# A change to a kernel

A Trainium2 kernel in raw Bass. Each change is traced through the code before it is run; then its result is given, and at the end why.

## The inputs

From the reference program:

~~~python
D_MODEL = 1024
BATCH = 1
SEQ = 256
DEPTH = 2
GRID_W = 64
CTX_LEN = 256
N_MIXERS = 2
HEAD_DIM = 64
DA_HEADS = D_MODEL // (2 * HEAD_DIM)
NA_HEADS = D_MODEL // HEAD_DIM
NA_WIN_ROWS = 8
NA_WIN_COLS = 16
D_FF = ((8 * D_MODEL + 3 * 256 - 1) // (3 * 256)) * 256
ROPE_THETA = 10000.0
Q_BLOCK = 128
EPS = 1e-6
DEPTH_2 = 1
D_CONV = D_MODEL
CONV_WIDTH = 3
MLA_HEADS = 8
QK_NOPE = 128
QK_ROPE = 64
V_HEAD = 128
Q_LORA = 256
KV_LORA = 128
MEM_LEN = 256
MEM_HEADS = 4
MEM_HEAD_DIM = D_MODEL // MEM_HEADS
N_EXPERTS = 16
EXPERT_FF = 1024
CAPACITY_FACTOR = 2
IN_COLS = 3 * D_CONV + Q_LORA + KV_LORA + QK_ROPE + 2 * D_MODEL
_drawn_inputs = setup_inputs
def setup_inputs(seed=0):
    out = dict(first_inputs(seed))
    for name, value in second_inputs(seed + 1).items():
        if name != "x":
            out[name + "_2"] = value
    return out
def setup_inputs(seed=0):
    import zlib
    import numpy as np
    out = dict(_drawn_inputs(seed))
    spreads = {}
    factors = {'norm_mix': 2.88,
     'da_lambda_q1': 4.303,
     'da_lambda_k1': 8.0,
     'da_subln': 3.575,
     'na_rpb': 8.0,
     'norm_mix_g_2': 2.962,
     'conv_b_2': 5.307,
     'q_norm_g_2': 8.0,
     'kv_norm_g_2': 8.0,
     'b_gate_2': 5.979,
     'norm_mem_g_2': 8.0,
     'norm_memkv_g_2': 8.0,
     'norm_moe_g_2': 3.894,
     'norm_final_g_2': 2.828}
    for name, (base, spread) in spreads.items():
        noise = np.random.default_rng([zlib.crc32(name.encode()), seed]).standard_normal(out[name].shape)
        drawn = base * np.exp(spread * noise) if base else spread * noise
        out[name] = __import__('jax').numpy.asarray(drawn.astype(out[name].dtype))
    for name, factor in factors.items():
        out[name] = (out[name] * factor).astype(out[name].dtype)
    return out
~~~

## The kernel

This version passes the check below. Parts that the changes do not touch are left out, as marked.

~~~python
from contextlib import ExitStack
import numpy as np
import concourse.bass as bass
from concourse import mybir
F32 = mybir.dt.float32
I32 = mybir.dt.int32
U32 = mybir.dt.uint32
ALU = mybir.AluOpType
ACT = mybir.ActivationFunctionType
AX = mybir.AxisListType
P = 128
D = 1024
# ... lines 13 to 27 left out
NE = 16
# ... lines 29 to 43 left out
_CONST = [("ident", 128), ("ones", 128), ("rot_a", 128), ("rot_b", 128), ("cos", LAT), ("sin", LAT),
          ("mask", GRID_W), ("inv", 3 * 32), ("token", 2), ("halves", 2), ("groups", NE)]
# ... lines 46 to 113 left out
class Steps:
    def __init__(self, eng, sem):
        self.eng, self.sem, self.n = eng, sem, 0
    def link(self, ins):
        self.n += 1
        ins.then_inc(self.sem, 1)
        self.eng.wait_ge(self.sem, self.n)
def diffusion_moe_kernel(nc, t, out):
    st = plan()
    ctx = ExitStack()
    with ctx:
        def sb(name, shape, dt=F32):
            return ctx.enter_context(nc.sbuf_tensor(name, shape, dt))
        def sem(name):
            return ctx.enter_context(nc.semaphore(name))
# ... lines 129 to 146 left out
        ps = ctx.enter_context(nc.psum_tensor("ps", [P, 8, 512], F32))
        def const(name):
            a, b = CONST[name]
            return cst[:, a:b]
# ... lines 151 to 153 left out
        ident, ones = const("ident"), const("ones")
        thirty = sb("thirty", [P, 1])
        lat = slice(CTX, TOK)
# ... lines 157 to 173 left out
        memv = aux[:, 10240:12288].rearrange("p (k d) -> p k d", k=2)
        x2 = xn[:, :, 0:LAT]
        h2 = hT[:, :, lat]
        memT = big[:, 0:KC * LAT].rearrange("p (k t) -> p k t", k=KC)
        memG = big[:, KC * LAT:2 * KC * LAT].rearrange("p (k t) -> p k t", k=KC)
        sq_heads = aux[:, 0:KC * TOK].rearrange("p (k t) -> p k t", k=KC)
        E = work[:, 0:3072].rearrange("p (b c n) -> p b c n", b=3, c=2)
        PT = work[:, 3072:5120].rearrange("p (b n) -> p b n", b=4)
        anm = small[:, 100:104]
        asum, arec = small[:, 104:108], small[:, 108:112]
        early = [big[:, j * UNIT:(j + 1) * UNIT] for j in range(12)]
        early += [aux[:, 7168 + j * UNIT:7168 + (j + 1) * UNIT] for j in range(EARLY - len(early))]
        flat = ring[:, :, :].rearrange("p s n -> p (s n)")
        expert_ring = [flat[:, j * UNIT:(j + 1) * UNIT] for j in range(SLOTS * WIDE // UNIT)]
        expert_ring += [work[:, 5120:5120 + UNIT]]
        assert len(expert_ring) == EXPERT_SLOTS
        hs = aux[:, 0:2048].rearrange("p (s d) -> p s d", s=2)
        sel = aux[:, 2048:3072].rearrange("p (s n) -> p s n", s=2)
        gsel = aux[:, 3072:5120].rearrange("p (s e h n) -> p s e h n", s=2, e=NE, h=2)
        aff = aux[:, 5120:5152].rearrange("p (s e) -> p s e", s=2)
        affT = aux[0:NE, 5152:5408]
        top = aux[0:NE, 5408:5440]
        topi = aux[0:NE, 5440:5472].bitcast(U32)
        topf = aux[0:NE, 5472:5504]
        spread = aux[0:NE, 5504:6528].rearrange("p (a n) -> p a n", a=2)
        own = aux[0:NE, 6528:7040]
        grow = aux[:, 3072:4096]
        otok = aux[:, 0:2048].rearrange("p (q d) -> p q d", q=2)
        xe = aux[:, 11264:11776].rearrange("p (k n) -> p k n", k=KC)
        xg = xn
        gT = work[:, 0:2048].rearrange("p (g t) -> p g t", g=NE // 2)
        gx = work[:, 2048:2560].rearrange("p (h t) -> p h t", h=2)
        sg, hp = work[:, 2560:3072], work[:, 3072:3584]
        hTe = work[:, 3584:4096].rearrange("p (c n) -> p c n", c=4)
        ye = work[:, 4096:4608]
        s_small = sem("small_inputs_loaded")
        s_x = sem("tokens_loaded")
        s_early = sem("early_units_landed")
        s_tab = sem("second_tables_loaded")
        s_bias = sem("rpb_loaded")
        s_copies = sem("rpb_copied")
        s_biasm = sem("bias_masked")
        s_mem = sem("mem_loaded")
        s_land = [sem(f"unit_landed_{i}") for i in range(SLOTS)]
        s_eland = [sem(f"expert_unit_landed_{i}") for i in range(EXPERT_SLOTS)]
        s_used = sem("unit_used")
        s_chunk = sem("chunk_computed")
        s_freeA = sem("chunk_read_by_scalar")
        s_freeD = sem("chunk_read_by_vector")
        s_grow = sem("final_weight_loaded")
        s_acopy = sem("group_sums_in_sbuf")
        s_part = sem("group_sums")
        s_scond = sem("silu_of_cond")
        s_gain = sem("gains")
        s_lamin = sem("lambda_sums")
        s_lamex = sem("lambda_exps")
        s_sqA = sem("squares_by_scalar")
        s_stat = sem("mean_squares")
        s_diag = sem("rstd_diagonals")
        s_bc = sem("rstd_broadcast")
        s_nD = sem("normed_by_vector")
        s_nA = sem("shifted_by_scalar")
        s_scores = sem("scores")
        s_max = sem("score_max")
        s_exp = sem("exps")
        s_prob = sem("probs")
        s_pt = sem("probs_transposed")
        s_ptsb = sem("probs_transposed_in_sbuf")
        s_pv = sem("heads_out")
        s_osb = sem("heads_out_in_sbuf")
        s_rope = sem("rotated")
# ... lines 245 to 250 stand in the diff
        s_moeD = sem("moe_vector")
        s_moeA = sem("moe_scalar")
        s_sg = sem("expert_silu")
        s_he = sem("expert_hidden")
        s_xe = sem("expert_tokens")
        s_gx = sem("expert_gates_staged")
        s_hturn = sem("expert_hidden_turned")
        s_hT = sem("expert_hidden_turned_in_sbuf")
        s_ye = sem("expert_out_in_sbuf")
        s_scat = sem("expert_out_scattered")
        s_half = sem("expert_out_scattered_to_first_tokens")
        s_ssq = sem("output_squares")
        s_res = sem("output_rows")
        s_out = sem("output_stored")
        c_dve = sem("vector_steps")
        norms = [
            ("nmem", memT, memG, KC, LAT, "memkv", 0, None),
            ("n0", hT[:, :, :], xn[:, :, :], KC, TOK, "mix0", 0, 0),
            ("sub", xn[:, :, :], xn[:, :, :], KC, TOK, "subln", 2, None),
            ("n1", hT[:, :, :], xn[:, :, :], KC, TOK, "ffn0", 0, 1),
            ("n2", hT[:, :, :], xn[:, :, :], KC, TOK, "mix1", 0, 2),
            ("n3", h2, x2, KC, LAT, "ffn1", 0, 3),
            ("nfm", h2, x2, KC, TOK, "final", 0, None),
            ("nq", u[:, 24:26, :], u[:, 24:26, :], 2, LAT, "qn", 1, None),
            ("nkv", u[:, 26:27, :], u[:, 26:27, :], 1, LAT, "kvn", 2, None),
            ("nq2", h2, x2, KC, LAT, "mem", 0, None),
            ("nmoe", h2, x2, KC, LAT, "moe", 0, None),
        ]
        NORM, nd, na = {}, 0, 0
        for n, (name, src, dst, nk, T, g, inv, m) in enumerate(norms):
            NORM[name] = dict(n=n, src=src, dst=dst, nk=nk, T=T, g=g, inv=inv, m=m, n0=nd, a0=na)
            nd += nk
            na += nk if m is not None else 0
            NORM[name].update(nd=nd, na=na)
        MODS = [(0, 0), (0, 3), (1, 0), (1, 3)]
        def da_jobs():
            for h in range(8):
                for q in (0, 2, 1, 3):
                    n = CTX if q < 2 else TOK
                    yield dict(
                        n=n, da=True,
                        scores=[[(qk[64 * c:64 * c + 64, h, q * P:q * P + P], qk[64 * c:64 * c + 64, 8 + h, 0:n], 0, n)]
                                for c in range(2)],
                        groups=[[(None, k) for k in range(n // P)]],
                        pv=[[(0, P, q * P, vv[:, k, h * P:h * P + P], k * P, P, k == 0, k == n // P - 1)
                             for k in range(n // P)]],
                        first=q == 0, evac=xn[:, h, :] if q == 3 else None, out=(0, P, TOK))
        def na_jobs():
            for h in range(HEADS):
                o, c = 64 * (h % 2), h // 2
                yield dict(
                    n=TOK, da=False,
                    scores=[[(qk[o:o + 64, c, CTX + p * P:CTX + p * P + P], qk[o:o + 64, 8 + c, :], 0, TOK),
                             (ident, bias[:, p, h, :], CTX, LAT)] for p in range(2)],
                    groups=[[(p, 2 * g + k) for k in range(2) for p in range(2)] for g in range(2)],
                    pv=[[(o, 64, 0, vv[:, 2 * g + k, h * 64:h * 64 + 64], k * 256, 256, g + k == 0, g + k == 2)
                         for k in range(2)] for g in range(2)],
                    first=h % 2 == 0, evac=xn[:, c, 0:LAT] if h % 2 else None, out=(0, P, LAT))
        def mla_jobs():
            for h in range(MLA_H):
                o = 64 * (h % 2)
                yield dict(
                    n=LAT, da=False,
                    scores=[[(mq[:, h, p * P:p * P + P], mk[:, h, :], 0, LAT),
                             (mq[o:o + 64, 8 + h // 2, p * P:p * P + P], u[o:o + 64, 43, :], 0, LAT)]
                            for p in range(2)],
                    groups=[[(p, k) for k in range(2) for p in range(2)]],
                    pv=[[(0, P, 0, mv[:, k, h * P:h * P + P], k * 256, 256, k == 0, k == 1) for k in range(2)]],
                    first=True, evac=x2[:, h, :], out=(0, P, LAT))
        def mem_jobs():
            for h in range(MEM_H):
# ... lines 322 to 344 left out
        def _(sp):
# ... lines 346 to 383 left out
            def pair_units(i, base, pair, parts):
                for part, name in enumerate(parts):
                    for j in range(16):
# ... lines 387 to 390 left out
                        sp.dma_start(expert_ring[slot],
                                     t[name][i * 16 + (16 * pair + KC * (j % 2) + j // 2)])\
# ... lines 393 to 401 left out
        def _(pool):
# ... lines 403 to 420 left out
            pool.tensor_tensor(bm, bm, const("mask").unsqueeze(1).to_broadcast([P, P, GRID_W]),
# ... lines 422 to 429 left out
        def _(pe):
# ... lines 431 to 527 left out
            def norm_sums(name):
                N = NORM[name]
                nk = N["nk"]
                inv = const("inv")[:, 32 * N["inv"]:32 * N["inv"] + 32]
                for k in range(nk):
                    o = 32 * (k % 4)
                    pe.wait_ge(s_sqA, N["n0"] + k + 1)
# ... lines 535 to 540 left out
            def norm_stat(name, src=stats):
                N = NORM[name]
# ... lines 543 to 571 left out
            def norm_bc(name):
                N = NORM[name]
# ... lines 574 to 624 left out
            def rotate(c, pair, rot):
                if c >= 4:
                    pe.wait_ge(s_ropeD, c - 3)
                for n, a in enumerate(pair):
# ... lines 629 to 639 left out
            rows(st["memk"], lambda k: memG[:, k, :], LAT, ready=(s_nD, NORM["nmem"]["n0"] + 1),
                 between=norm_steps("nmem"))
            tokens(st["memva"], lambda k, q: memG[:, k, q * P:(q + 1) * P], 2,
                   lambda c: norm_sums("n0") if c == 0 else None)
            ada_turn(0, 0)
            norm_stat("n0", stats2[:, 0, :])
            tokens(st["memvb"], lambda k, q: memG[:, k, q * P:(q + 1) * P], 2,
                   lambda c: norm_bc("n0") if c == 0 else None)
            rows(st["q0"], lambda k: xn[:, k, :], TOK, ready=(s_nA, NORM["n0"]["a0"] + 1))
            rows(st["k0"], lambda k: xn[:, k, :], TOK)
            ada_turn(0, 1)
            def rotate_two(c):
                if c == 0:
                    pe.wait_ge(s_freeA, st["k0"].a1)
                rotate(c, [qk[:, 2 * c, lat], qk[:, 2 * c + 1, lat]], const("rot_a"))
# ... lines 655 to 660 left out
            rows(st["wo0"], lambda k: xn[:, k, :], TOK, ready=(s_nD, NORM["sub"]["n0"] + 1))
# ... lines 662 to 677 left out
            rows(st["win"], lambda k: x2[:, k, :], LAT, ready=(s_nD, NORM["nfm"]["n0"] + 1))
# ... lines 679 to 681 left out
                        norm_sums(name)
                    elif c == 6 * n + 3:
                        norm_stat(name)
                    elif c == 6 * n + 5:
                        norm_bc(name)
            rows(st["wing"], lambda k: x2[:, k, :], LAT, between=small_norms)
            rows(st["winr"], lambda k: x2[:, k, :], LAT)
            pe.wait_ge(s_nD, NORM["nkv"]["nd"])
            small_rows = [("uq", 4, 2, lambda k: u[:, 24 + k, :]), ("uk", 8, 1, lambda k: u[:, 26, :])]
            for name, mper, nk, rhs in small_rows:
                s = st[name]
                for c in range(s.chunks):
                    j = c // mper
                    if c % mper == 0:
                        landed(s.u0, 0, j)
                    bank_free(s, 0, c)
                    for k in range(nk):
                        n = (c % mper) * nk + k
                        mm = pe.matmul(ps[:, bank(s, c), 0:LAT], ring[:, slot(s.u0, j), n * P:(n + 1) * P], rhs(k),
                                       start=k == 0, stop=k == nk - 1)
                    computed(s, c, mm)
            for c, pair in enumerate(([mq[:, 8, :], mq[:, 9, :]], [mq[:, 10, :], mq[:, 11, :]], [u[:, 43, :]])):
                rotate(8 + c, pair, const("rot_b"))
            s = st["uv"]
            landed(s.u0, 0, 0)
            for c in range(4):
                bank_free(s, 0, c)
                computed(s, c, pe.matmul(ps[:, bank(s, c), 0:512], u[:, 26, (c // 2) * P:(c // 2 + 1) * P],
                                         ring[:, slot(s.u0, 0), (c % 2) * 512:(c % 2 + 1) * 512], start=True,
                                         stop=True))
            all_read(st["uv"])
            pe.wait_ge(s_ropeD, 11)
            attention("mla")
            heads_read("mla")
            pe.wait_ge(s_conv, 1)
            rows(st["conv"], lambda k: u[:, 8 + k, :], LAT)
            rows(st["mla"], lambda k: x2[:, k, :], LAT)
            pe.wait_ge(s_freeD, st["mla"].d1)
            rows(st["mix"], lambda k: u[:, 16 + k, :], LAT)
            rows(st["memq"], lambda k: x2[:, k, :], LAT, ready=(s_nD, NORM["nq2"]["n0"] + 1),
                 between=norm_steps("nq2"))
            all_read(st["memq"])
            attention("mem")
            heads_read("mem")
            rows(st["memo"], lambda k: x2[:, k, :], LAT)
            norm_whole("nmoe")
            for k in range(KC):
                o = 32 * (k % 4)
                pe.wait_ge(s_nD, NORM["nmoe"]["n0"] + k + 1)
                mm = pe.matmul(ps[o:o + 32, 5, 0:LAT], wr[:, k, :], x2[:, k, :], start=k < 4, stop=k >= 4)
            mm.then_inc(s_logits, 1)
            for q in range(2):
                for k in range(KC):
                    mm = pe.transpose(ps[:, 2 * q + k // 4, (k % 4) * P:(k % 4 + 1) * P],
                                      x2[:, k, q * P:(q + 1) * P], ident)
                if q == 0:
                    pe.wait_ge(s_acopy, NORM["nmoe"]["n"] + 2)
                    for r in range(2):
                        lg = pe.matmul(ps[:, 4, NE * r:NE * r + NE], stats[:, r * P:(r + 1) * P], const("groups"),
                                       start=True, stop=True)
                    lg.then_inc(s_moe, 1)
            mm.then_inc(s_moe, 1)
            pe.wait_ge(s_moeD, 1)
            for q in range(2):
                mm = pe.transpose(ps[0:NE, 7, q * P:(q + 1) * P], aff[:, q, :], ident)
            mm.then_inc(s_moe, 1)
            pe.wait_ge(s_moeA, 1)
            for q in range(2):
                for k in range(KC):
                    pe.matmul(ps[:, 2 * q + k // 4, (k % 4) * P:(k % 4 + 1) * P], h2[:, k, q * P:(q + 1) * P], ident,
                              start=k % 4 == 0, stop=False, skip_group_check=True)
            pe.wait_ge(s_moeD, 2)
# ... lines 754 to 760 stand in the diff
                                   sel[:, q, 0:P], start=q == 0, stop=q == 1)
# ... lines 762 to 767 stand in the diff
                                   start=q == 0, stop=q == 1)
                mm.then_inc(s_moe, 1)
            def turned_choices(k):
                if k not in (2, 5):
                    return
                r = k // 3
                pe.wait_ge(s_moeA, 2 + KC + r)
                for g in range(4):
                    for q in range(2):
                        o = (g % 2) * LAT + q * P
                        mm = pe.transpose(
                            ps[:, 6 + g // 2, o:o + P],
                            gsel[:, q, 8 * r + 2 * g:8 * r + 2 * g + 2, :, :].rearrange("p e h n -> p (e h n)"), ident)
                mm.then_inc(s_moe, 1)
            def product(i, base, part, lhs, ahead=False, between=None):
                for j in range(16):
                    k, e = j // 2, j % 2
                    n = 16 * part + j
                    if ahead:
                        src = early[j]
                    else:
                        pe.wait_ge(s_eland[(base + n) % EXPERT_SLOTS],
                                   i * (48 // EXPERT_SLOTS * 16) + 16 * ((base + n) // EXPERT_SLOTS + 1))
                        src = expert_ring[(base + n) % EXPERT_SLOTS]
                    for h in range(2):
                        o = 64 * e + 32 * h
                        mm = pe.matmul(ps[o:o + 32, (4, 5, 7)[part], :], lhs(k, e), src[:, h * 512:(h + 1) * 512],
                                       start=k == 0, stop=k == KC - 1)
                    if not ahead:
                        mm.then_inc(s_used, 1)
                    if between and e:
                        between(k)
                return mm
            def pair_steps(i, pair, base):
                pe.wait_ge(s_xe, i + (pair + 1))
                product(i, base, 0, lambda k, e: xe[:, k, e * CAP:(e + 1) * CAP],
                        between=other_tokens if pair == 0 else None)
                if pair == 0:
                    pe.wait_ge(s_moeD, 4)
                product(i, base, 1, lambda k, e: xe[:, k, e * CAP:(e + 1) * CAP],
                        between=turned_choices if pair == 0 else None)
                if pair == 0:
                    pe.wait_ge(s_moeA, 4 + KC)
                pe.wait_ge(s_he, i + (pair + 1))
                for c in range(4):
                    mm = pe.transpose(ps[:, 6, c * P:(c + 1) * P], hp[:, c * P:(c + 1) * P], ident)
                mm.then_inc(s_hturn, 1)
                pe.wait_ge(s_hT, i + (pair + 1))
                if pair == 0:
                    pe.wait_ge(s_early, 16 * EARLY)
                mm = product(i, base, 2,
                             lambda k, e: hTe[:, k % 4, 64 * e + 32 * (k // 4):64 * e + 32 * (k // 4) + 32],
                             ahead=pair == 0)
                if pair == 0:
                    mm.then_inc(s_moe, 1)
                pe.wait_ge(s_ye, i + (pair + 1))
                pe.wait_ge(s_gx, i + (pair + 1))
                for q in range(2):
                    if q:
                        mm.then_inc(s_half, 1)
                    for h in range(2):
                        mm = pe.matmul(ps[:, 2 * q + h, :], gx[:, h, q * P:(q + 1) * P], ye, start=False, stop=False,
                                       skip_group_check=True)
                mm.then_inc(s_scat, 1)
            pair_steps(0, 0, 0)
            with pe.Fori(0, NE // 2 - 1) as i:
                pair_steps(i, 1, 32)
        def chunk_ready(eng, s, i, c, per=0):
            which, n = s.raises(c)
            eng.wait_ge(s_used if which == "used" else s_chunk, i * (per * s.units // s.chunks) + n)
        def square_inputs(name, k):
            added = {"n1": "wo0", "n2": "down0", "n3": "wo1", "nfm": "down1", "nq2": "mix", "nmoe": "memo"}
            if name in added:
                return s_freeD, st[added[name]].d0 + k + 1
            return {"nmem": (s_mem, 16), "n0": (s_x, 32), "sub": (s_osb, k + 1), "nq": (s_freeA, st["win"].a1),
                    "nkv": (s_freeA, st["win"].a1)}[name]
        @block.scalar
        def _(act):
            def squares(name, only=None):
                N = NORM[name]
                dst, T = (sq_heads, TOK) if name == "sub" else (sq, N["src"].shape[-1])
                if N["n"] and not only:
                    act.wait_ge(s_part, N["n"])
                for k in range(N["nk"]) if only is None else (only,):
                    act.wait_ge(*square_inputs(name, k))
                    ins = act.activation(dst[:, k, 0:T], N["src"][:, k, :], ACT.Square)
                    if name == "nfm":
                        ins = act.activation(dst[:, k, T:2 * T], N["src"][:, k, :], ACT.Square, scale=col("final", k))
                    ins.then_inc(s_sqA, 1)
            def group_sums(name, dst=stats):
                N = NORM[name]
                act.wait_ge(s_part, N["n"] + 1)
                if name == "sub":
                    act.activation(stats2, ps[:, 5:7, :], ACT.Copy).then_inc(s_acopy, 1)
                else:
                    g = 32 * min(N["nk"], 4)
                    act.activation(dst[0:g, 0:N["T"]], ps[0:g, 5, 0:N["T"]], ACT.Copy).then_inc(s_acopy, 1)
            def ada_rows(l, g, bank=None):
                s = st[f"ada{l}{g}"]
                chunk_ready(act, s, 0, 0)
                act.activation(stats, ps[:, bank or s.c0 % 4, :], ACT.Copy).then_inc(s_freeA, 1)
            def shift(name):
                N = NORM[name]
                l, part = MODS[N["m"]]
                for k in range(KC):
                    act.wait_ge(s_nD, N["n0"] + k + 1)
                    if N["T"] == TOK:
                        act.activation(xn[:, k, 0:CTX], xn[:, k, 0:CTX], ACT.Identity,
                                       bias=mod[:, l, 8 * part + k, 0:1])
                        dst = xn[:, k, lat]
                    else:
                        dst = xn[:, k, 0:LAT]
                    act.activation(dst, dst, ACT.Identity, bias=mod[:, l, 8 * part + k, 1:2]).then_inc(s_nA, 1)
            def copy_out(s, dst, scale=1.0, func=ACT.Copy, bias_col=None, only=None):
                for c in only or range(s.chunks):
                    chunk_ready(act, s, 0, c)
                    d = dst(c)
                    src = ps[:, (s.c0 + c) % 4, 0:d.shape[-1]]
                    if bias_col is not None:
                        act.activation(d, src, func, bias=bias_col(c)).then_inc(s_freeA, 1)
                    else:
                        act.activation(d, src, func, scale=scale).then_inc(s_freeA, 1)
            def silu(s, T):
                def one(i, m):
                    chunk_ready(act, s, i, 2 * m, 8)
                    if m >= 2 or not isinstance(i, int):
                        act.wait_ge(s_freeD, i * 4 + (s.d0 + m - 1))
                    act.activation(silu_out[:, m % 2, 0:T], ps[:, (s.c0 + 2 * m) % 4, 0:T],
                                   ACT.Silu).then_inc(s_freeA, 1)
                for m in range(2):
                    one(0, m)
                with act.Fori(0, (FC - 2) // 4) as i:
                    for m in range(4):
                        one(i, 2 + m)
            def exps(j):
                J, bf = jobs[j], j % 2
                act.wait_ge(s_max, j + 1)
                if j >= 3:
                    act.wait_ge(s_pt, groups_before(j - 2))
                for p in range(2):
                    mm = act.activation(E[:, j % 3, p, 0:J["n"]], ps[:, 4 + 2 * bf + p, 0:J["n"]], ACT.Exp,
                                        bias=anm[:, 2 * bf + p:2 * bf + p + 1],
                                        accum_out=asum[:, 2 * bf + p:2 * bf + p + 1])
                mm.then_inc(s_exp, 1)
            def turned(j):
                J = jobs[j]
                for g, blocks in enumerate(J["groups"]):
                    G, w = J["g0"] + g, len(blocks) * P
                    act.wait_ge(s_pt, G + 1)
                    if G >= 4:
                        act.wait_ge(s_pv, G - 3)
                    act.activation(PT[:, G % 4, 0:w], ps[:, G % 2, 0:w], ACT.Copy).then_inc(s_ptsb, 1)
            def attention(name):
                a, b, _, _ = JOBS[name]
                for i in range(a, b + 2):
                    if a <= i - 2:
                        turned(i - 2)
                    if i < b:
                        exps(i)
                    done = i - BEHIND - 1
                    if name == "da" and done >= a and jobs[done]["evac"] is not None:
                        squares("sub", jobs[done]["o"])
                if name == "da":
                    for j in range(b + 2 - BEHIND - 1, b):
                        if jobs[j]["evac"] is not None:
                            squares("sub", jobs[j]["o"])
            squares("nmem")
            act.wait_ge(s_small, 48)
            act.wait_ge(s_scond, 1)
            act.activation(scond[:, :, 0:2], cond[:, :, :], ACT.Silu).then_inc(s_scond, 1)
# ... lines 938 to 945 stand in the diff
                act.activation(memv[:, q, 512 * half:512 * half + 512], ps[:, (s.c0 + q) % 4, :], ACT.Identity,
                               scale=memr[:, q:q + 1]).then_inc(s_freeA, 1)
            act.wait_ge(s_diag, 1)
            memory_values(0, 0)
            group_sums("n0", stats2[:, 0, :])
            memory_values(0, 1)
            memory_values(1, 0)
            act.wait_ge(s_gain, 2)
            shift("n0")
            memory_values(1, 1)
            copy_out(st["q0"], lambda c: qk[:, c, :], scale=0.125)
            ada_rows(0, 1, bank=6)
            copy_out(st["k0"], lambda c: qk[:, 8 + c, :])
            copy_out(st["v0"], lambda c: vv[:, c % 4, (c // 4) * 512:(c // 4 + 1) * 512])
            attention("da")
            group_sums("sub")
            ada_rows(0, 2)
            squares("n1")
            group_sums("n1")
            ada_rows(1, 0)
            shift("n1")
            silu(st["gu0"], TOK)
            squares("n2")
            group_sums("n2")
            ada_rows(1, 1)
            shift("n2")
            copy_out(st["q1"], lambda c: qk[:, c, lat], scale=0.125)
            copy_out(st["k1"], lambda c: qk[:, 8 + c, :])
            copy_out(st["v1"], lambda c: vv[:, c % 4, (c // 4) * 512:(c // 4 + 1) * 512])
            attention("na")
            squares("n3")
            group_sums("n3")
            ada_rows(1, 2)
            shift("n3")
            silu(st["gu1"], LAT)
            squares("nfm")
            group_sums("nfm")
            s = st["win"]
            rest = s.units % SLOTS
            for c in range(rest):
                chunk_ready(act, s, 0, c)
                act.activation(u[:, c, :], ps[:, (s.c0 + c) % 4, 0:LAT], ACT.Copy).then_inc(s_freeA, 1)
            with act.Fori(0, s.units // SLOTS) as i:
                for c in range(rest, rest + SLOTS):
                    chunk_ready(act, s, i, c, SLOTS)
                    act.activation(big[:, bass.ds(i * (SLOTS * LAT) + c * LAT, LAT)], ps[:, (s.c0 + c) % 4, 0:LAT],
                                   ACT.Copy).then_inc(s_freeA, 1)
            def gates(a, b):
                copy_out(st["wing"], lambda c: u[:, 27 + c, :], func=ACT.Sigmoid,
                         bias_col=lambda c: col("b_gate", c), only=range(a, b))
            squares("nq")
            gates(0, 2)
            group_sums("nq")
            squares("nkv")
            gates(2, 8)
            group_sums("nkv")
            gates(8, 16)
            copy_out(st["winr"], lambda c: u[:, 43, :])
            copy_out(st["uq"], lambda c: mq[:, c, :], scale=float(192 ** -0.5))
            copy_out(st["uk"], lambda c: mk[:, c, :])
            copy_out(st["uv"], lambda c: mv[:, c // 2, (c % 2) * 512:(c % 2 + 1) * 512])
            attention("mla")
            squares("nq2")
            group_sums("nq2")
            attention("mem")
            squares("nmoe")
            group_sums("nmoe")
            act.wait_ge(s_logits, 1)
            act.activation(stats[:, 0:LAT], ps[:, 5, 0:LAT], ACT.Copy).then_inc(s_acopy, 1)
            act.wait_ge(s_rmax, 1)
            for q in range(2):
                ins = act.activation(aff[:, q, :], ps[:, 4, NE * q:NE * (q + 1)], ACT.Exp,
                                     bias=small[:, 120 + q:121 + q], accum_out=small[:, 122 + q:123 + q])
            ins.then_inc(s_rexp, 1)
            act.wait_ge(s_moe, 2)
            for q in range(2):
                ins = act.activation(hs[:, q, :].rearrange("p (a b) -> p a b", a=2), ps[:, 2 * q:2 * q + 2, :],
                                     ACT.Copy)
            ins.then_inc(s_moeA, 1)
# ... lines 1025 to 1029 left out
            def pair_steps(i, pair, base):
# ... lines 1031 to 1041 left out
                act.wait_ge(s_hturn, i + (pair + 1))
# ... lines 1043 to 1056 left out
        def _(dve):
# ... lines 1058 to 1067 left out
            def weighted(name, k):
                N = NORM[name]
# ... lines 1070 to 1078 left out
            def rstd(name, n, r=rs):
                dve.wait_ge(s_stat, NORM[name]["n"] + 1)
                v = var[:, 0:n]
                if name == "sub":
                    for b in range(2):
                        ins = dve.tensor_scalar(
# ... lines 1085 to 1087 left out
                    link(ins)
# ... lines 1089 to 1108 left out
            def scale(name, bc):
                N = NORM[name]
                for k in range(N["nk"]):
                    src, dst = N["src"][:, k, :], N["dst"][:, k, :]
                    if N["m"] is None:
                        ins = dve.scalar_tensor_tensor(dst, src, col(N["g"], k), bc, ALU.mult, ALU.mult)
                    elif N["T"] == TOK:
                        for c, sl in enumerate((slice(0, CTX), lat)):
                            ins = dve.scalar_tensor_tensor(dst[:, sl], src[:, sl], gain[:, N["m"], k, c:c + 1],
                                                           bc[:, sl], ALU.mult, ALU.mult)
                    else:
                        ins = dve.scalar_tensor_tensor(dst, src, gain[:, N["m"], k, 1:2], bc, ALU.mult, ALU.mult)
                    ins.then_inc(s_nD, 1)
# ... lines 1122 to 1132 left out
            def ada(l, g):
# ... lines 1134 to 1136 left out
                for o in range(2):
                    ins = dve.tensor_tensor(mod[:, l, 16 * g:16 * g + 16, o].rearrange("p (j c) -> p j c", j=4),
# ... lines 1139 to 1141 left out
                ins.then_inc(s_freeD, 1)
# ... lines 1143 to 1222 left out
            for a in range(2):
                link(dve.tensor_tensor(small[:, 128:192], lamv[:, 2 * a, :], lamv[:, 2 * a + 1, :], ALU.mult))
                ins = dve.tensor_reduce(lams[:, a:a + 1], small[:, 128:192], AX.X, ALU.add)
                if a == 0:
                    link(ins)
            ins.then_inc(s_gain, 1)
# ... lines 1229 to 1240 left out
            norm("n0")
            ada(0, 1)
            rope(0, [qk[:, 2 * c:2 * c + 2, lat] for c in range(8)], const("cos"), const("sin"))
# ... lines 1244 to 1266 left out
            link(dve.tensor_scalar(var[:, 0:2], ps[:, 4, 0:2], EPS, None, ALU.add))
            link(dve.scalar_tensor_tensor(var[:, 2:4], var[:, 0:2], EPS, ps[:, 4, 2:4], ALU.mult, ALU.add))
            newton(var[:, 0:4], rs[:, 0:4], tmp[:, 0:4])
            diagonal(rs[:, 0:4], 4)
            link(dve.tensor_tensor(small[:, 128:136], col("final", 0, 8), col("mix2", 0, 8), ALU.mult))
            bc = spread_row(4)
            for k in range(KC):
                dve.scalar_tensor_tensor(x2[:, k, :], hT[:, k, lat], small[:, 128 + k:129 + k], bc[:, LAT:2 * LAT],
                                         ALU.mult, ALU.mult).then_inc(s_nD, 1)
            for k in range(KC):
                ins = dve.scalar_tensor_tensor(hT[:, k, lat], hT[:, k, lat], col("final", k), bc[:, 0:LAT], ALU.mult,
                                               ALU.mult)
            link(ins)
            norm("nq")
            norm("nkv")
            link(dve.tensor_tensor(u[:, 0:8, :], u[:, 0:8, :], u[:, 16:24, :], ALU.mult))
            for k in range(KC):
                ins = dve.tensor_scalar(u[:, 16 + k, :], u[:, k, :], col("conv_w", 8 + k), col("conv_b", k), ALU.mult,
                                        ALU.add)
            link(ins)
            for tap, o, i in ((0, slice(1, LAT), slice(0, LAT - 1)), (2, slice(0, LAT - 1), slice(1, LAT))):
                for k in range(KC):
                    ins = dve.scalar_tensor_tensor(u[:, 16 + k, o], u[:, k, i], col("conv_w", 8 * tap + k),
                                                   u[:, 16 + k, o], ALU.mult, ALU.add)
                link(ins)
            dve.tensor_tensor(u[:, 8:16, :], u[:, 8:16, :], u[:, 16:24, :], ALU.mult).then_inc(s_conv, 1)
            dve.wait_ge(s_tab, 16)
            rope(8, [mq[:, 8:10, :], mq[:, 10:12, :], u[:, 43:44, :]], const("cos"), const("sin"))
            attention("mla")
            s = st["conv"]
            for c in range(KC):
                chunk_ready(dve, s, 0, c)
                dve.tensor_tensor(u[:, c, :], ps[:, (s.c0 + c) % 4, 0:LAT], u[:, 27 + c, :], ALU.mult)\
                   .then_inc(s_freeD, 1)
            s = st["mla"]
            for c in range(KC):
                chunk_ready(dve, s, 0, c)
                link(dve.tensor_tensor(u[:, 16 + c, :], ps[:, (s.c0 + c) % 4, 0:LAT], u[:, 35 + c, :], ALU.mult))
                dve.tensor_tensor(u[:, 16 + c, :], u[:, 16 + c, :], u[:, c, :], ALU.add).then_inc(s_freeD, 1)
            s = st["mix"]
            for c in range(KC + 1):
                if c < KC:
                    add(s, c)
                if c:
                    dve.wait_ge(s_freeD, s.d0 + c)
                    weighted("nq2", c - 1)
            rstd("nq2", 2)
            scaled_out(st["memq"], mq, 1.0 / 16.0, broadcast(rs[:, 0:2], 2))
            attention("mem")
            for c in range(KC):
                add(st["memo"], c)
            norm("nmoe")
            dve.wait_ge(s_moe, 1)
            link(dve.tensor_reduce(small[:, 118:120], ps[:, 4, 0:2 * NE].rearrange("p (q e) -> p q e", q=2), AX.X,
                                   ALU.max))
            dve.tensor_scalar(small[:, 120:122], small[:, 118:120], -1.0, None, ALU.mult).then_inc(s_rmax, 1)
            dve.wait_ge(s_rexp, 1)
            link(dve.reciprocal(small[:, 126:128], small[:, 122:124]))
            dve.tensor_tensor(aff, aff, small[:, 126:128].unsqueeze(2).to_broadcast([P, 2, NE]),
                              ALU.mult).then_inc(s_moeD, 1)
            dve.wait_ge(s_moe, 3)
            link(dve.tensor_copy(affT, ps[0:NE, 7, 0:LAT]))
            for r in range(CAP // 8):
                a = slice(8 * r, 8 * r + 8)
                link(dve.max(top[:, a], affT))
                link(dve.max_index(topi[:, a], top[:, a], affT))
                link(dve.match_replace(affT, top[:, a], affT, -1.0))
            link(dve.tensor_copy(topf, topi))
            dve.wait_ge(s_tab, 32)
            blocks = own.rearrange("p (e n) -> p e n", e=NE)
            for a, v in enumerate((topf, top)):
                ins = dve.tensor_tensor(spread[:, a, :].rearrange("p (e n) -> p e n", e=NE), blocks,
# ... lines 1339 to 1347 stand in the diff
                    ins = dve.tensor_tensor(gsel[:, q, :, h, :], ps[:, 5, :].rearrange("p (e n) -> p e n", e=NE),
                                            sel[:, q, :].rearrange("p (e n) -> p e n", e=NE), ALU.mult)
            ins.then_inc(s_moeD, 1)
            u0 = st["experts"].u0
            def pair_steps(i, pair, base, last=False):
                dve.wait_ge(s_sg, i + (pair + 1))
                dve.wait_ge(s_used, i * 48 + (base + 32))
                dve.tensor_tensor(hp, sg, ps[:, 5, :], ALU.mult).then_inc(s_he, 1)
                if pair == 0:
                    dve.wait_ge(s_moeA, 4 + KC)
                for h in range(2):
                    ins = dve.tensor_scalar(gx[:, h, :], work[:, bass.ds(i * LAT + pair * LAT, LAT)],
                                            const("halves")[:, h:h + 1], None, ALU.mult)
                ins.then_inc(s_gx, 1)
                if not last:
                    dve.tensor_copy(xe, xg[:, :, bass.ds(i * (2 * CAP) + (pair + 1) * 2 * CAP, 2 * CAP)])\
                       .then_inc(s_xe, 1)
                    dve.wait_ge(s_scat, i + (pair + 1))
            pair_steps(0, 0, u0)
            with dve.Fori(0, NE // 2 - 2) as i:
                pair_steps(i, 1, u0 + 32)
            pair_steps(NE // 2 - 2, 1, u0 + 32, last=True)
            dve.wait_ge(s_ssq, 2)
            link(dve.tensor_scalar(var[:, 0:2], small[:, 112:114], 1.0 / D, EPS, ALU.mult, ALU.add))
            newton(var[:, 0:2], rs[:, 0:2], tmp[:, 0:2])
            dve.wait_ge(s_grow, 16)
            for q in range(2):
                dve.scalar_tensor_tensor(otok[:, q, :].rearrange("p (a b) -> p a b", a=2), ps[:, 2 * q:2 * q + 2, :],
                                         rs[:, q:q + 1], grow.rearrange("p (a b) -> p a b", a=2), ALU.mult,
                                         ALU.mult).then_inc(s_res, 1)
def _rope_tables(seq, first):
    f = np.float32
    if first:
        half = HD // 2
        freqs = (f(1.0) / (f(10000.0) ** (np.arange(0, half, 2, dtype=f) / f(half)))).astype(f)
        pos = np.arange(seq)
        ar = (pos // GRID_W).astype(f)[:, None] * freqs
        ac = (pos % GRID_W).astype(f)[:, None] * freqs
        ang = np.concatenate([ar, ar, ac, ac], axis=-1)
    else:
        inv = (f(1.0) / (f(10000.0) ** (np.arange(0, HD, 2, dtype=f) / f(HD)))).astype(f)
        a = np.arange(seq, dtype=f)[:, None] * inv
        ang = np.concatenate([a, a], axis=-1)
    ang = np.concatenate([ang, ang], axis=-1).T
    return np.cos(ang).astype(f), np.sin(ang).astype(f)
def _rotation(half):
    m = np.zeros((P, P), np.float32)
    for b in range(0, P, 2 * half):
        for j in range(half):
            m[b + half + j, b + j] = -1.0
            m[b + j, b + half + j] = 1.0
    return m
def _constants():
    c = np.zeros((P, NCONST), np.float32)
    def put(name, v):
        c[:, CONST[name][0]:CONST[name][1]] = v
    put("ident", np.eye(P))
    put("ones", 1.0)
    put("rot_a", _rotation(HD // 4))
    put("rot_b", _rotation(HD // 2))
    cos, sin = _rope_tables(LAT, True)
    put("cos", cos)
    put("sin", sin)
    q = np.arange(P) % GRID_W
    start = np.clip(q - 8, 0, GRID_W - 16)
    k = np.arange(GRID_W)
    inside = (k[None, :] >= start[:, None]) & (k[None, :] < start[:, None] + 16)
    put("mask", np.where(inside, 0.0, NEG))
    put("inv", np.repeat([1.0 / 1024, 1.0 / 256, 1.0 / 128], 32)[None, :])
    put("halves", (np.arange(P)[:, None] // CAP % 2 == np.arange(2)[None, :]).astype(np.float32))
    put("groups", np.arange(P)[:, None] % 32 == np.arange(NE)[None, :])
    put("token", np.arange(P)[:, None] + np.array([[0, P]]))
# ... lines 1420 to 1480 left out
~~~

## The check

Each version is built for the chip and then run in the instruction-level simulator with its race detector on. The run must end, and the outputs must be finite and agree with the reference within bounds. A version can fail by a data race, a semaphore race, a deadlock, NaN or inf, wrong values, a read of memory that it has not written, or a refusal by the build. The simulator fills memory that was never written with NaN and refuses most reads of bytes that still belong to an earlier tile.

## Change 1, to the kernel above

~~~diff
--- before.py
+++ after.py
@@ -245,6 +245,7 @@
         s_ropeD = sem("rotation_used")
         s_conv = sem("conv_ready")
         s_logits = sem("router_group_sums")
+        s_sel = sem("first_choices")
         s_rmax = sem("router_max")
         s_rexp = sem("router_exp")
         s_moe = sem("moe_pe")
@@ -754,7 +755,7 @@
             for a in range(2):
                 mm = pe.matmul(ps[:, 4 + a, :], ones[0:NE, :], spread[:, a, :], start=True, stop=True)
             mm.then_inc(s_moe, 1)
-            pe.wait_ge(s_moeD, 3)
+            pe.wait_ge(s_sel, 1)
             for k in range(KC):
                 for q in range(2):
                     mm = pe.matmul(ps[:, 6 + k // 4, (k % 4) * P:(k % 4 + 1) * P], hs[:, q, k * P:(k + 1) * P],
@@ -762,6 +763,8 @@
             mm.then_inc(s_moe, 1)
             u0 = st["experts"].u0
             def other_tokens(k):
+                if k == 0:
+                    pe.wait_ge(s_moeD, 3)
                 pe.wait_ge(s_moeA, max(2, 2 + k - 1))
                 for q in range(2):
                     mm = pe.matmul(ps[:, 6 + k % 2, P:512], hs[:, q, k * P:(k + 1) * P], sel[:, q, P:512],
@@ -938,8 +941,8 @@
             group_sums("nmem")
             act.wait_ge(s_gain, 1)
             act.activation(lams[:, 2:4], lams[:, 0:2], ACT.Exp).then_inc(s_lamex, 1)
+            squares("n0")
             ada_rows(0, 0, bank=6)
-            squares("n0")
             def memory_values(half, q):
                 s = st[("memva", "memvb")[half]]
                 chunk_ready(act, s, 0, q)
@@ -1339,9 +1342,11 @@
                                         v.unsqueeze(1).to_broadcast([NE, NE, CAP]), ALU.mult)
             ins.then_inc(s_moeD, 1)
             dve.wait_ge(s_moe, 4)
-            for q in range(2):
-                ins = dve.tensor_scalar(sel[:, q, :], ps[:, 4, :], const("token")[:, q:q + 1], None, ALU.is_equal)
-            ins.then_inc(s_moeD, 1)
+            for cut, signal in ((slice(0, P), s_sel), (slice(P, 512), s_moeD)):
+                for q in range(2):
+                    ins = dve.tensor_scalar(sel[:, q, cut], ps[:, 4, cut], const("token")[:, q:q + 1], None,
+                                            ALU.is_equal)
+                ins.then_inc(signal, 1)
             dve.wait_ge(s_moeD, 3)
             for q in range(2):
                 for h in range(2):
~~~

### Trace

1. The hunks in order.
 - Semaphores: `s_sel` is added, one more hardware semaphore.
 - Tensor queue, before the first choice matmuls: `s_moeD` 3 becomes `s_sel` 1. Touched: `hs`, `sel[:, q, 0:P]`, banks 6 and 7.
 - Tensor queue, `other_tokens(0)`: `s_moeD` 3 is now waited here. It reads `sel[:, q, P:512]` and writes banks 6 and 7, columns 128 to 511.
 - Scalar queue: `squares("n0")` moves ahead of `ada_rows(0, 0, bank=6)`. Touched: `sq`, `hT`, `stats`, `s_sqA`, `s_freeA`.
 - Vector queue: the `is_equal` pair is cut in two. Columns 0:128 signal `s_sel`, and columns 128:512 signal `s_moeD`. It reads bank 4 and writes `sel`.

2. Semaphore budget. The chip has 256 per core. The printed list holds roughly 60 names plus two lists of size SLOTS and EXPERT_SLOTS, and the `pair_units` arithmetic divides 48 by EXPERT_SLOTS, so that list is at most 48. The total cannot be formed exactly, but one more is a small growth.

3. Values of `s_moeD`. The increments are 1 after `aff`, 2 after `spread`, 3 after the second cut and 4 after `gsel`. The total is the same as before, so the later waits for 4 on the tensor queue keep their meaning. `s_sel` goes to 1 once and is waited once. Only vector increments each of them, so no other increment can meet either wait.

4. Does the vector engine's own `dve.wait_ge(s_moeD, 3)` still cover all of `sel` before `gsel` reads `sel[:, q, :]`? The first cut carries only `s_sel`, which vector never waits on. The four instructions run in a strict FIFO on one engine, and the Trainium skill's PSUM page names the vector queue as such. The fourth one's completion follows the three before it. The old text likewise signalled only the q=1 instruction and covered q=0 by it. Covered.

5. Operands of the cuts. `sel[:, q, 0:P]` and `ps[:, 4, 0:P]` are both [128,128]; the other cut gives [128,384] for both. The scalar `const("token")[:, q:q+1]` is [P,1]. There is one PSUM input and the output is fp32 in SBUF. This is legal for vector.

6. The first choice matmuls. They read `sel[:, q, 0:P]` for q = 0 and 1, which are both complete at `s_sel` 1. `hs` was complete at `s_moeA` 1, waited on earlier. Writes go to bank 6 for k 0 to 3 and bank 7 for k 4 to 7. Bank 7 had held the transpose of `aff`, which vector copied to `affT` before `s_moeD` 2. Meanwhile vector may still read bank 4 for the second cut, then bank 5 for `gsel`. Banks 6 and 7 are separate from those, so nothing collides at this point.

7. What follows on the tensor queue? After `mm.then_inc(s_moe, 1)` (value 5), `pair_steps(0, 0, 0)` begins with `pe.wait_ge(s_xe, i + (pair + 1))`, a wait for 1. Then comes `product(i, base, 0, ...)`. Its loop by hand:
 - j=0: k=0, e=0. Wait on `s_eland[0]` for 16. Two matmuls go to `ps[o:o + 32, (4, 5, 7)[part], :]` with part 0, so bank 4, partitions 0:32 and 32:64, all 512 columns, start=True. `between` is skipped, since e is 0.
 - j=1: k=0, e=1. Two matmuls go to bank 4, partitions 64:96 and 96:128. Only then does `between(0)` call `other_tokens(0)`, where `pe.wait_ge(s_moeD, 3)` sits.
 - j=8: k=4, e=0, bank 4 again, now behind the wait.
 - j=15: k=7, bank 4, then `other_tokens(7)`.
 So four matmuls overwrite all of bank 4 before the tensor queue has waited for `s_moeD` 3.

8. Who reads bank 4 until then? The second cut: `dve.tensor_scalar(sel[:, q, cut], ps[:, 4, cut], ...)` with cut 128:512, q=0 and 1. In the old text the wait for `s_moeD` 3 stood ahead of the choice matmuls and hence ahead of `product`. Now it does not. Is there another chain that carries those two reads to the tensor queue before j=0?
 - `s_sel` 1 is signalled before the second cut starts, so it carries nothing of it.
 - `s_xe` 1: the printed vector code raises `s_xe` only inside its `pair_steps`, for the next pair, after `s_he`. That in turn needs `s_used` 32, which comes from the tensor engine's own products. The first value must therefore come from elsewhere, and the scalar lines 1025 to 1029, which follow the `hs` copy, are the place left. They are left out. The data for `xe` come from banks 6 and 7 after `s_moe` 5, and that now depends on `s_sel` alone. A wait there for `s_moeD` 3 is not printed, and it would not have been needed before, because `s_moe` 5 implied it.
 - `s_eland[0]` 16 is a DMA completion. The issuing conditions are left out, and no printed line ties them to `sel`; the destination is the ring.
 - `s_moeD` 2 was reached earlier and precedes the reads.
 No printed edge orders the two reads with the writes.

9. Would time hide it? The second cut is two instructions of 384 elements per lane, about a microsecond in all, while the tensor engine has sixteen choice matmuls and a scalar copy to pass. In a usual schedule the reads end first and the numbers come out right. That is duration, not order: the PSUM page requires a semaphore guard by bank and quadrant, and bank 4 has none between vector's read and the write. A race detector judges by the edges. The pair overlaps in real bytes too, columns 128:512 of bank 4.

10. The second product. Part 1 writes bank 5, which `gsel` reads, and `pe.wait_ge(s_moeD, 4)` stands ahead of it. Part 2 writes bank 7 behind `pe.wait_ge(s_moeA, 4 + KC)`. Neither is affected by the change.

11. Scalar move. `squares("n0")` waits `s_part` 1 (n is 1) and `s_x` 32; both come from the nmem sums and from loads. Could the tensor queue need `ada_rows`' `s_freeA` before `s_part` 1? `group_sums("nmem")` already waited for that value just above, so it is met. The printed tensor order has `norm_sums("n0")` ahead of `ada_turn(0, 0)`, which suits the new order. `s_x` would block only if the token load hung on the ada copy; the sync lines are left out. `squares` does not touch `stats` or `s_freeA`, so `ada_rows` keeps its increment number. The place of `sq` is left out, so an alias with bytes the ada matmuls read cannot be settled. Nothing printed shows a fault.

12. Weighing. The move on the scalar queue shows no fault, and the cut of `sel` is covered for `gsel` and both choice reads. The fault that stands is in steps 7 and 8: the first four expert matmuls write bank 4 with no order against vector's second `is_equal` pair. It exists on every schedule as a missing edge, while values would probably stay right. The forecast is a reported data race on PSUM bank 4; what could upset it is an unseen wait on the scalar queue before `s_xe`.

Verdict before the run: it fails with a data race (chance of passing: 13 in 100).

### Result

The version failed with a data race.

~~~text
PsumBankConflict: PSUM bank conflict (core 0): PE WRITE(ps) and the earlier DVE READ(ps) both use PSUM bank 4, partitions 0-31, and nothing orders them: the earlier instruction is DVE instruction #808 and engine PE is only synchronized with DVE instructions through #806.
Prior Instruction I-8289 : DVE TensorScalarPtr out=[dt.float32@aux_set+2688:[[12288, 128], [1, 384]]] in=[dt.float32@ps_set+2176:[[4096, 128], [1, 384]], dt.float32@cst_set+1185:[[1204, 128], [1, 1]]] op0=AluOpType.is_equal reverse0=False op1=AluOpType.bypass reverse1=False apply_transpose=False is_tensor_scalar_addr=False is_scalar_tensor_tensor=False is_tensor_tensor_scan=False negate_second_output=False  update:S[moe_vector]++1
Current Instruction I-5250 :  PE Matmult wait:S[expert_unit_landed_0]>=16 out=[dt.float32@ps_set+2048:[[4096, 32], [1, 512]]] in=[dt.float32@ring_set:[[11264, 128], [1, 512]], dt.float32@aux_set+11264:[[12288, 128], [1, 32]]] start_tensor_calc=True stop_tensor_calc=False tile_size=(128, 32) tile_position=(0, 0) 
~~~

## Trying a fix

Steps 7 and 8 found it: DVE #808 is the second cut's q=1 read of bank 4, signalling `moe_vector`; PE, synchronized only through #806, writes 512 columns there in `product` at j=0. The `s_moeD` 3 wait must precede `product`, once, leaving the first choices on `s_sel`.

~~~diff
--- before.py
+++ after.py
@@ -764,6 +764,4 @@
             u0 = st["experts"].u0
             def other_tokens(k):
-                if k == 0:
-                    pe.wait_ge(s_moeD, 3)
                 pe.wait_ge(s_moeA, max(2, 2 + k - 1))
                 for q in range(2):
@@ -804,4 +802,6 @@
             def pair_steps(i, pair, base):
                 pe.wait_ge(s_xe, i + (pair + 1))
+                if pair == 0:
+                    pe.wait_ge(s_moeD, 3)
                 product(i, base, 0, lambda k, e: xe[:, k, e * CAP:(e + 1) * CAP],
                         between=other_tokens if pair == 0 else None)
~~~

The wait now stands before the first write of bank 4 and still covers `sel[:, q, P:512]` for every `other_tokens`. Vector needs only `s_moe` 4 to reach `s_moeD` 3, raised before this wait, so no cycle arises. Counts stay unchanged, and the fourth increment follows the counted third. The remaining risk is a later fault that the stop hid, or a left-out line that relied on `s_moe` 5 implying the second cut. Chance of passing: 90 in 100.

The patched version passed the check.

The pass confirms that the missing order was the fault; the patched version was not run on a chip. The patch cures it: vector's late reads of bank 4 now come before every expert write there. The first choices stay on `s_sel`, so that overlap is kept; only the j=0 and j=1 products lose their chance to overlap the second cut. The scalar move passed along with the rest, not tested alone.

## Why change 1 failed

The deciding rule, from the Trainium skill's PSUM page, is that accesses by two engines to one bank and quadrant need a semaphore between them. The chip does not stall: an overlap raises a collision and can spoil data. The missing edge is thus real there too; intervening work may hide it (not run). In the passing kernel the wait for `s_moeD` 3 stood before the choice matmuls and so protected bank 4.

The trace in hindsight. The forecast was right, by the real cause, and steps 7 and 8 decided it.
Step 1 is false where it says of `other_tokens(0)` "writes banks 6 and 7": `6 + k % 2` gives bank 6 for k=0. Step 8 is false in "needs `s_used` 32": vector's first call has base `u0`, so the threshold is `u0` + 32. Neither touches the verdict.
Step 8 rested on the left-out scalar lines for the first `s_xe`; the message settles that they bring no later vector order. Step 11 left the place of `sq` open; the patched version keeps that move, so the check found no fault in it. Step 2's total was an estimate, and the place it gives for the division is not borne out by the print: `48 // EXPERT_SLOTS` stands in `product`, and the printed lines of `pair_units`, some of which are left out, hold no such division.

To carry over. When one signal is split so that a consumer may start early, list every later access by another engine to the PSUM bank and quadrants that the remaining reads still use, and check that each is ordered after those reads, by a wait on the late signal or by another chain of waits; a wait before the first use of the late data may come too late for that.
